# A change to a kernel

A Trainium2 kernel in Tile. Each change is traced through the code before it is run; then its result is given, and at the end why.

## The inputs

From the reference program:

~~~python
D_MODEL = 1024
BATCH = 1
SEQ = 1024
DEPTH = 1
D_RNN = D_MODEL
RNN_HEADS = 8
RNN_BLOCK = D_RNN // RNN_HEADS
RNN_CONV = 4
RG_C = 8.0
ATT_HEADS = 8
HEAD_DIM = 128
ATT_WIDTH = ATT_HEADS * HEAD_DIM
Q_BLOCK = 128
D_FF = 3 * D_MODEL
FFN_CONV = 3
EPS = 1e-6
IN_SPLITS = (D_RNN, D_RNN, ATT_WIDTH, ATT_WIDTH, ATT_WIDTH, D_MODEL, D_MODEL)
D_IN = sum(IN_SPLITS)
kernel_name = "hybrid_rglru_stickbreak_adaln_convffn"
_drawn_inputs = setup_inputs
def setup_inputs(seed: int = 0) -> dict:
    key = jax.random.key(seed)
    ks = jax.random.split(key, 24)
    n = jax.random.normal
    L, D = DEPTH, D_MODEL
    u = jax.random.uniform(ks[10], (L, D_RNN), minval=0.9, maxval=0.999)
    a0 = u ** (1.0 / RG_C)
    lam = jnp.log(a0) - jnp.log1p(-a0)
    return {
        "x": n(ks[0], (BATCH, SEQ, D), jnp.float32),
        "c": n(ks[1], (BATCH, D), jnp.float32),
        "ada_w": n(ks[2], (L, D, 6 * D), jnp.float32) * (0.5 * D ** -0.5),
        "ada_b": n(ks[3], (L, 6 * D), jnp.float32) * 0.01,
        "norm1_g": 1.0 + 0.05 * n(ks[4], (L, D), jnp.float32),
        "w_in": n(ks[5], (L, D, D_IN), jnp.float32) * D ** -0.5,
        "conv_w": n(ks[6], (L, RNN_CONV, D_RNN), jnp.float32) * RNN_CONV ** -0.5,
        "conv_b": n(ks[7], (L, D_RNN), jnp.float32) * 0.01,
        "rg_wa": n(ks[8], (L, RNN_HEADS, RNN_BLOCK, RNN_BLOCK), jnp.float32) * RNN_BLOCK ** -0.5,
        "rg_ba": n(ks[9], (L, D_RNN), jnp.float32) * 0.01,
        "rg_wx": n(ks[11], (L, RNN_HEADS, RNN_BLOCK, RNN_BLOCK), jnp.float32) * RNN_BLOCK ** -0.5,
        "rg_bx": n(ks[12], (L, D_RNN), jnp.float32) * 0.01,
        "rg_lambda": lam.astype(jnp.float32),
        "q_norm_g": 1.0 + 0.05 * n(ks[13], (L, HEAD_DIM), jnp.float32),
        "k_norm_g": 1.0 + 0.05 * n(ks[14], (L, HEAD_DIM), jnp.float32),
        "w_out": n(ks[15], (L, D, D), jnp.float32) * D ** -0.5,
        "norm2_g": 1.0 + 0.05 * n(ks[16], (L, D), jnp.float32),
        "ffn_up": n(ks[17], (L, D, 2 * D_FF), jnp.float32) * D ** -0.5,
        "ffn_conv_w": n(ks[18], (L, FFN_CONV, 2 * D_FF), jnp.float32) * FFN_CONV ** -0.5,
        "ffn_conv_b": n(ks[19], (L, 2 * D_FF), jnp.float32) * 0.01,
        "ffn_down": n(ks[20], (L, D_FF, D), jnp.float32) * D_FF ** -0.5,
    }
def setup_inputs(seed=0):
    import zlib
    import numpy as np
    out = dict(_drawn_inputs(seed))
    spreads = {}
    factors = {'ada_b': 2.856,
     'conv_b': 5.451,
     'rg_ba': 64.0,
     'rg_bx': 25.317,
     'q_norm_g': 8.0,
     'k_norm_g': 8.0,
     'ffn_conv_b': 8.0}
    for name, (base, spread) in spreads.items():
        noise = np.random.default_rng([zlib.crc32(name.encode()), seed]).standard_normal(out[name].shape)
        drawn = base * np.exp(spread * noise) if base else spread * noise
        out[name] = __import__('jax').numpy.asarray(drawn.astype(out[name].dtype))
    for name, factor in factors.items():
        out[name] = (out[name] * factor).astype(out[name].dtype)
    return out
~~~

## The kernel

This version passes the check below. Parts that the changes do not touch are left out, as marked.

~~~python
import math
from contextlib import ExitStack
import concourse.bass as bass
import concourse.tile as tile
from concourse import mybir
from concourse._compat import with_exitstack
from concourse.masks import make_identity
F32 = mybir.dt.float32
F32R = mybir.dt.float32r
I32 = mybir.dt.int32
BF16 = mybir.dt.bfloat16
AF = mybir.ActivationFunctionType
ALU = mybir.AluOpType
P = 128
S = 1024
D = 1024
NB = D // P
H2 = 512
HEADS = 8
DFF = 3072
NF = DFF // P
# ... lines 22 to 24 left out
COLS = [("g1", 8), ("cb", 8), ("ba", 8), ("bx", 8), ("lam", 8), ("g2", 8), ("gq", 1), ("gk", 1), ("cw", 32),
        ("ab", 48), ("fb", 48), ("fw", 144)]
BUFS = {"raw": 2, "wh": 4, "wl": 4, "pre": 4, "beta": 3, "sg": 4}
# ... lines 28 to 30 left out
def trunk(ctx, tc, x, x_t, c, cols, ada_t, w_in, rg_w, w_out, ffn_up, ffn_down, out):
# ... lines 32 to 35 left out
    tt = nc.vector.tensor_tensor
    stt = nc.vector.scalar_tensor_tensor
# ... lines 38 to 40 left out
    B = ctx.enter_context(tc.tile_pool(name="B", bufs=8))
    W = ctx.enter_context(tc.tile_pool(name="W", bufs=2))
    def atile(name):
        return A.tile([P, H2], F32R, tag="a", name=name)
    def btile(name):
        return B.tile([P, S], F32, tag="b", name=name)
    def lo_of(out_, full, hi_):
        return tt(out=out_, in0=full, in1=hi_.bitcast(F32), op=ALU.subtract)
    ident = cst.tile([P, P], F32, name="ident")
    make_identity(nc, ident)
    sel = W.tile([P, 4, P], F32, tag="raw", name="sel").rearrange("p k m -> p (k m)")[:, :256].rearrange("p (a b) -> p a b", a=16)
# ... lines 52 to 67 left out
    cb = one.enter_context(tc.tile_pool(name="cb", bufs=1)).tile([P, D], F32, name="cb")
    gqs = cst.tile([P, 1], F32, name="gqs")
    def rsqrt(pool, src, p, n, scale, name):
# ... lines 71 to 74 left out
        tsc(out=m, in0=src, scalar1=scale, scalar2=EPS, op0=ALU.mult, op1=ALU.add)
        tsc(out=y, in0=m.bitcast(I32), scalar1=1, scalar2=None, op0=ALU.logical_shift_right)
        tsc(out=y, in0=y, scalar1=-1.0, scalar2=float(0x5F3759DF), op0=ALU.mult, op1=ALU.add)
        cur = y.bitcast(F32)
        for _ in range(3):
            stt(out=t, in0=cur, scalar=-0.5, in1=cur, op0=ALU.mult, op1=ALU.mult)
            tt(out=t, in0=t, in1=m, op=ALU.mult)
            stt(out=r, in0=t, scalar=1.5, in1=cur, op0=ALU.add, op1=ALU.mult)
# ... lines 83 to 90 left out
    m1 = one.enter_context(tc.tile_pool(name="m1", bufs=1))
    def wsplit(w, j, n, name, ahead=AHEAD, lo_eng=None):
        kk = 4 // n
        parts = []
        with tc.high_priority(offset=ahead):
            for i in range(NB // kk):
                raw = W.tile([P, kk, n * P], F32, tag="raw", name=f"{name}r{i}", bufs=2)
                for b in range(n):
                    nc.sync.dma_start(raw[:, :, b * P:(b + 1) * P], w[j + b, :, kk * i:kk * i + kk, :])
                wh = W.tile([P, kk, n * P], F32R, tag="wh", name=f"{name}h{i}", bufs=4)
                wl = W.tile([P, kk, n * P], F32R, tag="wl", name=f"{name}l{i}", bufs=4)
                nc.scalar.copy(wh, raw)
                (lo_eng or nc.vector).tensor_tensor(out=wl, in0=raw, in1=wh.bitcast(F32), op=ALU.subtract)
                parts.append((wh, wl))
        return parts
    def dot(t, n):
        stt(out=t, in0=t, scalar=1.0, in1=cb, op0=ALU.mult, op1=ALU.mult, accum_out=mod[:, n:n + 1])
    def modulate(t, n):
        dot(t, n)
        tt(out=mod[:, n:n + 1], in0=mod[:, n:n + 1], in1=col("ab", n), op=ALU.add)
    def halves(t, hf):
        return t[:, hf * H2:(hf + 1) * H2]
    def gemm(acc, parts, hi, lo, hfs, ks=range(NB)):
        for k in ks:
            wh, wl = parts[k // 4]
            for i, (w, r) in enumerate(((wh, hi), (wh, lo), (wl, hi))):
# ... lines 117 to 121 left out
    def load_modulation(j):
        if j == 0:
            both = m1.tile([P, 2, D], F32, tag="vh", name="ada0")
# ... lines 125 to 127 left out
        elif j % 3 < 2:
            both = m1.tile([P, 2, D], F32, tag=("vh", "vl")[j % 3], name=f"ada{j}")
            nc.sync.dma_start(both, ada_t.rearrange("(n p) k -> p n k", p=P)[:, j:j + 9:8, :])
            sh, sc = both[:, 0], both[:, 1]
        else:
            sh = m1.tile([P, D], F32, tag="ah", name=f"ada{j}", bufs=2)
            sc = m1.tile([P, D], F32, tag="al", name=f"ada{8 + j}", bufs=2)
# ... lines 135 to 137 left out
    def scale_shift(j, sc, sh):
# ... lines 139 to 141 left out
        stt(out=s1[:, j:j + 1], in0=mod[:, 8 + j:9 + j], scalar=ab1[:, j:j + 1], in1=col("g1", j),
            op0=ALU.add, op1=ALU.mult)
        return tt(out=mod[:, j:j + 1], in0=mod[:, j:j + 1], in1=col("ab", j), op=ALU.add)
    def first_split(comp, rtag, htag, ltag, eng):
        parts = []
        for i in range(2):
            raw = (W if rtag == "raw" else m1).tile([P, 4, P], F32, tag=rtag, name=f"w{comp}_0r{i}", bufs=BUFS[rtag])
            nc.sync.dma_start(raw, w_in[comp * NB, :, 4 * i:4 * i + 4, :])
            wh = (W if htag == "wh" else m1).tile([P, 4, P], F32R, tag=htag, name=f"w{comp}_0h{i}", bufs=BUFS[htag])
            wl = (W if ltag == "wl" else m1).tile([P, 4, P], F32R, tag=ltag, name=f"w{comp}_0l{i}", bufs=BUFS[ltag])
            nc.scalar.copy(wh, raw)
            eng.tensor_tensor(out=wl, in0=raw, in1=wh.bitcast(F32), op=ALU.subtract)
# ... lines 154 to 169 left out
    xnT = [btile(f"xnT{j}") for j in range(NB)]
    for j in range(NB):
        nc.sync.dma_start(xnT[j], x_t[j * P:(j + 1) * P, :])
    nc.sync.dma_start(cb, c.broadcast_to((P, D)))
    ada0 = load_modulation(0)
    first_w = {3: first_split(3, "raw", "wh", "wl", nc.gpsimd)}
# ... lines 176 to 179 left out
    with tc.high_priority(offset=AHEAD):
        for j in range(NB):
            sq = m1.tile([P, S], F32, tag="y", name=f"sq{j}", bufs=2)
            if j in WHOLE:
                last = act(halves(sq, 0), halves(xnT[j], 0), AF.Square)
                tt(out=halves(sq, 1), in0=halves(xnT[j], 1), in1=halves(xnT[j], 1), op=ALU.mult)
                terms = [(tmp, sq)]
            else:
                sh = m1.tile([P, S], F32R, tag="ah", name=f"sh{j}", bufs=2)
                sl_ = m1.tile([P, S], F32R, tag="al", name=f"sl{j}", bufs=2)
# ... lines 190 to 192 left out
                else:
                    eng = nc.gpsimd if j % 2 == 0 else nc.vector
                    eng.tensor_tensor(out=sq, in0=xnT[j], in1=xnT[j], op=ALU.mult)
                lo_of(sl_, sq, sh)
                terms = [(sel2, sh), (sel2, sl_)]
            for n, (sel_, s_) in enumerate(terms):
                for t in range(NB):
                    mm(st, sel_[:, t], s_[:, t * P:(t + 1) * P], start=(j + t + n == 0),
# ... lines 201 to 207 left out
        act(t_, st, AF.Sqrt, scale=1.0 / D, bias=eps[:R2])
        tsc(out=m, in0=st, scalar1=1.0 / D, scalar2=EPS, op0=ALU.mult, op1=ALU.add)
        nc.vector.reciprocal(r, t_)
        stt(out=t_, in0=r, scalar=-0.5, in1=r, op0=ALU.mult, op1=ALU.mult)
        tt(out=t_, in0=t_, in1=m, op=ALU.mult)
        stt(out=r, in0=t_, scalar=1.5, in1=r, op0=ALU.add, op1=ALU.mult)
        nc.vector.tensor_copy(rr, r)
        split_done = lo_of(rr[32:R2], r[32:R2], rr[32:R2])
        rbs = m1.tile([P, S], F32, tag="y", name="rbs", bufs=2)
# ... lines 217 to 219 left out
        for hf in range(2):
            after = tt(out=halves(xnT[0], hf), in0=halves(xnT[0], hf), in1=rb[hf], op=ALU.mult)
            nc.scalar.copy(halves(rbs, hf), rb[hf])
# ... lines 223 to 225 left out
    for j in range(NB):
# ... lines 227 to 231 left out
        with tc.high_priority(offset=AHEAD):
            if j > 0:
                nc.gpsimd.tensor_tensor(out=xnT[j], in0=xnT[j], in1=rbs, op=ALU.mult)
            for hf in range(2):
                sl = halves(xnT[j], hf)
                hi[j][hf] = atile(f"hh{j}_{hf}")
                lo[j][hf] = atile(f"hl{j}_{hf}")
                for dst in (hi[j][hf], sl):
                    act(dst, sl, AF.Identity, bias=mod[:, j:j + 1], scale=s1[:, j:j + 1])
                last = lo_of(lo[j][hf], sl, hi[j][hf])
# ... lines 242 to 253 left out
    tt(out=ts_, in0=ts_, in1=tu, op=ALU.mult)
    tt(out=tz, in0=ts_, in1=ts_, op=ALU.mult)
    nc.vector.memset(tu, 1.0 / 17)
    for m in (15, 13, 11, 9, 7, 5, 3, 1):
        tt(out=tu, in0=tu, in1=tz, op=ALU.mult)
        nc.vector.tensor_scalar_add(tu, tu, 1.0 / m)
    tt(out=tu, in0=tu, in1=ts_, op=ALU.mult)
    tsc(out=tz, in0=lam, scalar1=-1.0, scalar2=0.0, op0=ALU.mult, op1=ALU.max)
    stt(out=sp8, in0=tu, scalar=2.0, in1=tz, op0=ALU.mult, op1=ALU.add)
# ... lines 263 to 266 left out
    dram = ctx.enter_context(tc.tile_pool(name="dr", bufs=1, space=bass.MemoryType.DRAM))
    ybd = dram.tile([HEADS, P, S], F32, name="ybd")
    gts = dram.tile([2, D], F32, name="gts")
    rkd = dram.tile([HEADS, S], F32, name="rkd")
    x2d = dram.tile([NB, P, D], F32, name="x2d")
    h2d = dram.tile([NB, P, H2], F32, name="h2d")
    yed = dram.tile([NF, P, S], F32, name="yed")
    td = dram.tile([NF, P, S], F32, name="td")
    def proj(comp, h, evac):
        parts = wsplit(w_in, comp * NB + h, 1, f"w{comp}_{h}") if h or comp not in first_acc else None
        for hf in range(2):
# ... lines 278 to 288 left out
    def squares(st, base, hf, acc, nm):
# ... lines 290 to 292 left out
        lo_of(sl_, sq, sh)
        for s_ in (sh, sl_):
            for t in range(4):
                row = base + 4 * hf + t
                mm(st, selr[:, row], s_[:, t * P:(t + 1) * P], start=(row == 0 and s_ is sh),
                   stop=(row == 15 and s_ is sl_))
    def qk(h):
# ... lines 300 to 305 left out
        qh = B.tile([P, S], F32R, tag="b", name=f"qh{h}")
        ql = B.tile([P, S], F32R, tag="b", name=f"ql{h}")
        def evac_q(hf, acc):
            act(halves(qh, hf), acc, AF.Identity, scale=gqs)
            stt(out=halves(ql, hf), in0=acc, scalar=gqs, in1=halves(qh, hf).bitcast(F32),
                op0=ALU.mult, op1=ALU.subtract)
# ... lines 312 to 314 left out
        with tc.high_priority(offset=AHEAD):
# ... lines 316 to 322 left out
            kh = B.tile([P, S], F32R, tag="b", name=f"kh{h}")
            kl = B.tile([P, S], F32R, tag="b", name=f"kl{h}")
            for hf in range(2):
                rb = m1.tile([P, H2], F32, tag="prr", name=f"rb{h}_{hf}", bufs=4)
                nc.sync.dma_start(rb, halves(rkd[h:h + 1], hf).broadcast_to((P, H2)))
                tt(out=kg[hf], in0=rb, in1=kg[hf], op=ALU.mult)
                nc.scalar.copy(halves(kh, hf), kg[hf])
                lo_of(halves(kl, hf), kg[hf], halves(kh, hf))
        return qh, ql, kh, kl, rkq
    def values(h):
        parts = wsplit(w_in, 4 * NB + h, 2, f"wv{h}")
        vh = m1.tile([P, NB, 2 * P], F32R, tag="vh", name=f"vh{h}")
        vl = m1.tile([P, NB, 2 * P], F32R, tag="vl", name=f"vl{h}")
        for tq in range(4):
            hf = tq // 2
            acc = pp.tile([P, H2], F32, tag="acc", name=f"accv{h}_{tq}", bufs=2)
            for k in range(NB):
                wh, wl = parts[k // 2]
                for t in range(2):
                    ts_ = slice((tq % 2 * 2 + t) * P, (tq % 2 * 2 + t + 1) * P)
                    for i, (r, w) in enumerate(((hi, wh), (hi, wl), (lo, wh))):
                        mm(acc[:, t * 2 * P:(t + 1) * 2 * P], r[k][hf][:, ts_], w[:, k % 2],
                           start=(k == 0 and i == 0 and t == 0),
                           stop=(k == NB - 1 and i == 2 and t == 1), skip_group_check=True)
            with tc.high_priority(offset=AHEAD):
                sl = slice(2 * tq, 2 * tq + 2)
                src = acc.rearrange("p (t d) -> p t d", t=2)
                nc.scalar.copy(vh[:, sl], src)
                lo_of(vl[:, sl], src, vh[:, sl])
        return vh, vl
    def attention(h, y, qh, ql, kh, kl, rkq, vt):
        vh, vl = vt
        d0 = (h % 2) * P
        for g in range(NB // 2):
# ... lines 357 to 359 left out
            for e in range(2):
# ... lines 361 to 364 left out
                for i in range((qb + 4) // 4 - 1, -1, -1):
                    k0 = i * H2
                    n = min(H2, wd - k0)
                    last = right is None
# ... lines 369 to 385 left out
                    nc.vector.tensor_tensor_scan(out=rev, data0=rev, data1=rev,
                                                 initial=1.0 if last else right,
                                                 op0=ALU.mult, op1=ALU.bypass)
                    right = st[:, 0:1]
                    last_tt = tt(out=beta[:, :n], in0=beta[:, :n], in1=st[:, 1:n + 1], op=ALU.mult)
# ... lines 391 to 395 left out
                    nc.scalar.copy(ah[i][:, :nk, e], src)
                    lo_of(al[i][:, :nk, e], src, ah[i][:, :nk, e])
            ada = m1.tile([P, D], F32, tag="ada", name=f"ada{h}_{g}")
# ... lines 399 to 401 left out
            py = pp.tile([P, H2], F32, tag="py", name=f"py{h}_{g}", bufs=1)
            nkb = 2 * g + 2
            for kb in range(nkb):
                e0 = 1 if kb == 2 * g + 1 else 0
                for i, (vv, aa) in enumerate(((vh, ah), (vh, al), (vl, ah))):
                    mm(py[:, e0 * P:2 * P], vv[:, kb, d0:d0 + P], aa[kb // 4][:, kb % 4, e0:2],
                       start=(kb == 0 and i == 0), stop=(kb == nkb - 1 and i == 2))
            nc.scalar.copy(y[:, 2 * g * P:(2 * g + 2) * P], py[:, :2 * P])
# ... lines 410 to 417 left out
    def gate_row(i):
# ... lines 419 to 421 left out
        row = m1.tile([P, P], F32, tag="rs_m", name=f"gt{i}r")[:NB]
        nc.vector.tensor_copy(row, ptr)
        nc.sync.dma_start(gts[i].rearrange("(t p) -> t p", p=P), row)
    for h in range(HEADS):
        y = m1.tile([P, S], F32, tag="y", name=f"yb{h}", bufs=2)
        qkh = qk(h)
        if h % 2 == 0:
            sg = gate_b(h)
            vt = values(h)
# ... lines 431 to 436 left out
        for hf in range(2):
            tt(out=halves(y, hf), in0=halves(y, hf), in1=sg[hf], op=ALU.mult)
        nc.sync.dma_start(ybd[h], y)
    early_ga = []
    for h in range(4):
        early_ga.append(btile(f"ga{h}"))
        proj(5, h, lambda hf, acc: act(halves(early_ga[-1], hf), acc, AF.Sigmoid))
    stt(out=s2, in0=mod[:, 32:40], scalar=1.0, in1=col("g2", 0, 8), op0=ALU.add, op1=ALU.mult)
# ... lines 445 to 447 left out
    def acc_tile(name):
        return fps.tile([P, S], F32, tag="acc", name=name, bufs=3)
    m3 = ctx.enter_context(tc.tile_pool(name="m3", bufs=2, side="right"))
    wo = [[None, None] for _ in range(NB)]
    with ExitStack() as both:
        wo1 = both.enter_context(tc.tile_pool(name="wo1", bufs=1))
        def wo_rows(k, tags=None):
            h_, l_ = [], []
            for hf in range(2):
                raw = W.tile([P, H2], F32, tag="raw", name=f"wor{k}_{hf}", bufs=2)
                nc.sync.dma_start(raw, w_out[k * P:(k + 1) * P, hf * H2:(hf + 1) * H2])
                for lst, nm in ((h_, "h"), (l_, "l")):
                    if tags:
                        tag, n = tags[len(h_) + len(l_)]
# ... lines 462 to 464 left out
                nc.scalar.copy(h_[hf], raw)
                lo_of(l_[hf], raw, h_[hf])
            wo[k] = (h_, l_)
        m2 = both.enter_context(tc.tile_pool(name="m2", bufs=2))
        def proj2(comp, h):
            parts = wsplit(w_in, comp * NB + h, 1, f"w{comp}_{h}")
            acc = acc_tile(f"acc{comp}_{h}")
            gemm([halves(acc, 0), halves(acc, 1)], parts, hi, lo, (0, 1))
            return acc
        def t2(tag, h, hf, dt=F32, bufs=2):
            return m2.tile([P, H2], dt, tag=tag, name=f"{tag}{h}_{hf}", bufs=bufs)
        order = [None]
        def act_next(*args, **kw):
            with tc.issue_after(order[0]) if order[0] is not None else ExitStack():
                order[0] = act(*args, **kw).ins
        def lru_head(h):
            acc = proj2(0, h)
            raw = m2.tile([P, 2, P], F32, tag="rg", name=f"rg{h}")
            nc.sync.dma_start(raw, rg_w[h])
            gh = m2.tile([P, 2, P], F32R, tag="rgh", name=f"rgh{h}")
            gl = m2.tile([P, 2, P], F32R, tag="rgl", name=f"rgl{h}")
            nc.scalar.copy(gh, raw)
            lo_of(gl, raw, gh)
            xcs = []
            with tc.high_priority(offset=AHEAD):
                for hf in range(2):
# ... lines 491 to 493 left out
                    for d in (1, 2, 3):
                        i0 = max(0, d - o)
                        stt(out=xc[:, i0:], in0=acc[:, o + i0 - d:o + H2 - d], scalar=col("cw", (3 - d) * NB + h),
                            in1=xc[:, i0:], op0=ALU.mult, op1=ALU.add)
                    xcs.append(xc)
            rs, is_ = [], []
            for hf in range(2):
                xh, xl = t2("xh", h, hf, F32R, 1), t2("xl", h, hf, F32R, 1)
                nc.gpsimd.tensor_scalar(out=xh, in0=xcs[hf], scalar1=1.0, scalar2=None, op0=ALU.mult)
                lo_of(xl, xcs[hf], xh)
                for i, (b, nm, lst) in enumerate((("ba", "r", rs), ("bx", "i", is_))):
# ... lines 505 to 508 left out
                    dst = t2(nm, h, hf)
                    act_next(dst, pg, AF.Sigmoid, bias=col(b, h))
                    lst.append(dst)
            ths = []
            for hf in range(2):
                th = t2("th", h, hf)
                act_next(th, rs[hf], AF.Tanh, scale=sp8[:, h:h + 1])
                tt(out=is_[hf], in0=is_[hf], in1=xcs[hf], op=ALU.mult)
                ths.append(th)
            return rs, is_, ths
        def lru_tail(h, rs, is_, ths):
            as_, hs = [], []
            for hf in range(2):
# ... lines 522 to 524 left out
                stt(out=th, in0=rs[hf], scalar=1.0, in1=th, op0=ALU.add, op1=ALU.mult)
                as_.append(a)
            for hf in range(2):
                act_next(ths[hf], ths[hf], AF.Sqrt)
                tt(out=is_[hf], in0=is_[hf], in1=ths[hf], op=ALU.mult)
                y = t2("hs", h, hf)
                nc.vector.tensor_tensor_scan(out=y, data0=as_[hf], data1=is_[hf],
                                             initial=0.0 if hf == 0 else hs[0][:, H2 - 1:H2],
                                             op0=ALU.mult, op1=ALU.add)
                hs.append(y)
            return hs
        def gate(comp, h, func):
            acc = proj2(comp, h)
            gs = []
            for hf in range(2):
                gs.append(t2(f"gate{comp}", h, hf))
                with tc.high_priority(offset=AHEAD):
                    act_next(gs[hf], halves(acc, hf), func)
            return gs
        gt1 = wo1.tile([P, D], F32, name="gt1", bufs=1)
        nc.sync.dma_start(gt1, gts[0:1].broadcast_to((P, D)))
        for h in range(HEADS):
            mix.append(btile(f"mix{h}"))
            nc.sync.dma_start(mix[h], ybd[h])
            head = lru_head(h)
            gelu = gate(1, h, AF.Gelu_apprx_tanh)
            hs = lru_tail(h, *head)
            ga = gate(5, h, AF.Sigmoid) if h >= len(early_ga) else [halves(early_ga[h], hf) for hf in range(2)]
            for g in (gelu, ga):
                for hf in range(2):
                    tt(out=hs[hf], in0=hs[hf], in1=g[hf], op=ALU.mult)
            for hf in range(2):
                tt(out=halves(mix[h], hf), in0=halves(mix[h], hf), in1=hs[hf], op=ALU.add)
# ... lines 558 to 561 left out
        for hf in range(2):
            for k in range(NB):
                mh[k][hf] = atile(f"mh{k}_{hf}")
                ml[k][hf] = atile(f"ml{k}_{hf}")
                nc.scalar.copy(mh[k][hf], halves(mix[k], hf))
                lo_of(ml[k][hf], halves(mix[k], hf), mh[k][hf])
                if hf == 0 and k < 4:
                    wo_rows(4 + k, [(("xh", 1), ("xl", 1), ("xc", 2), ("xc", 2)), (("r", 2), ("r", 2), ("th", 2), ("th", 2)),
                                    (("i", 2), ("i", 2), ("aa", 2), ("aa", 2)),
                                    (("gate1", 2), ("gate1", 2), ("gate5", 2), ("gate5", 2))][k])
        x2 = []
        def out_block(t):
            hf, ts_ = t // 4, slice((t % 4) * P, (t % 4 + 1) * P)
            xt = btile(f"x2_{t}")
            nc.sync.dma_start(xt, x[t * P:(t + 1) * P, :])
            acc = acc_tile(f"ao{t}")
            for k in range(NB):
                wh, wl = wo[k]
                for i, (m, w) in enumerate(((mh, wh), (mh, wl), (ml, wh))):
                    for nf in range(2):
                        mm(halves(acc, nf), m[k][hf][:, ts_], w[nf],
                           start=(k == 0 and i == 0), stop=(k == NB - 1 and i == 2))
            for nf in range(2):
                og = m2.tile([P, H2], F32, tag="hs", name=f"og{t}_{nf}")
                tt(out=og, in0=halves(acc, nf), in1=halves(gt1, nf), op=ALU.mult)
                tt(out=halves(xt, nf), in0=og, in1=halves(xt, nf), op=ALU.add)
            x2.append(xt)
            nc.sync.dma_start(x2d[t], xt)
            junk = m2.tile([P, D], BF16, tag="hs", name=f"junk2_{t}")
            ss = m3.tile([P, 1], F32, tag="ss", name=f"ss2_{t}")
            act(junk, xt, AF.Square, accum_out=ss)
            r2 = rsqrt(m3, ss, P, 1, 1.0 / D, f"r2_{t}")
            act(xt, xt, AF.Identity, scale=r2)
        def normed(hf, j, dsts):
            px = fps.tile([P, H2], F32, tag="px", name=f"px2{hf}_{j}", bufs=2)
            for u in range(4):
                nc.tensor.transpose(px[:, u * P:(u + 1) * P], x2[4 * hf + u][:, j * P:(j + 1) * P], ident)
            for dst in dsts:
                act(dst, px, AF.Identity, bias=mod[:, 24 + j:25 + j], scale=s2[:, j:j + 1])
        Bm = {n: ([None] * 4, [None] * 4) for n in range(1, 8)}
        for t in range(4):
            out_block(t)
# ... lines 604 to 614 stand in the diff
    H = ctx.enter_context(tc.tile_pool(name="H", bufs=24, reuse_waits="tile"))
    F = ctx.enter_context(tc.tile_pool(name="F", bufs=1, reuse_waits="tile"))
    fps = banks.enter_context(tc.tile_pool(name="ups", bufs=2, space=bass.MemoryType.PSUM, reuse_waits="tile"))
    def bank_tile(name):
# ... lines 619 to 653 stand in the diff
            ks = slice(k * P, (k + 1) * P)
# ... lines 655 to 667 stand in the diff
            es, bank = banks_of.pop(f)[1], bank_tile(f"e2_{f}")
            product(bank, f, 2, True, True)
            tt(out=halves(es, 0), in0=bank, in1=halves(es, 1), op=ALU.add)
# ... lines 671 to 677 stand in the diff
                cs[f, i] = btile(f"c{j}")
                act(cs[f, i], y, AF.Identity, bias=col("fb", j), scale=col("fw", 2 * 48 + j))
            else:
                stt(out=cs[f, i][:, d:], in0=y[:, :S - d], scalar=col("fw", (2 - d) * 48 + j), in1=cs[f, i][:, d:],
                    op0=ALU.mult, op1=ALU.add)
        def gate():
            act(cs[f, 0], cs[f, 0], AF.Gelu_apprx_tanh)
# ... lines 685 to 851 stand in the diff
            hf = part % 2
            if part < 2:
                nc.sync.dma_start(t, td[f][:, hf * H2:(hf + 1) * H2])
            else:
                nc.sync.dma_start(t, ffn_down[f * P:(f + 1) * P, hf * H2:(hf + 1) * H2])
                nc.gpsimd.tensor_tensor(out=t, in0=t, in1=halves(gt2, hf), op=ALU.mult)
            draws[f, part] = t
        def down_part(f, part):
            place = f % 7
            tile_ = htile if place in (1, 5, 6) else atile
            dparts[f, part] = tile_(f"d{part}h{f}"), tile_(f"d{part}l{f}")
            split(draws.pop((f, part)), *dparts[f, part])
        todo = [(f, part) for f in range(NF) for part in (0, 2, 3, 1)]
        at = [0, 0]
        def prepare(n, upto):
            for _ in range(n):
                if at[1] == len(todo) or todo[at[1]][0] >= upto:
                    return
                while at[0] < min(at[1] + 6, len(todo)):
                    down_load(*todo[at[0]])
                    at[0] += 1
                down_part(*todo[at[1]])
                at[1] += 1
        up(NF - 1, {1: [lambda: prepare(2, 1)], 2: [lambda: prepare(2, 1)], 3: [lambda: prepare(1, 2)],
                    4: [lambda: prepare(1, 2)], 5: [lambda: prepare(2, 2)], 6: [lambda: prepare(4, 3)],
# ... lines 877 to 887 stand in the diff
                for nf in nfs:
                    mm(halves(acc, nf), dparts[f, hf][a][:, ts_], dparts[f, 2 + nf][w], start=(first and i == 0),
                       stop=(last and i == 2))
        for g0 in range(0, NF, GRP):
            final = g0 + GRP == NF
            for hf in range(2):
                ts_of = range(4 * hf, 4 * hf + 4)
                accs = {t: fps.tile([P, S], F32, tag="d", name=f"ad{t}_{g0}", bufs=4) for t in ts_of}
                def close(t, cs_, acc):
                    tt(out=x2[t][:, cs_], in0=acc[:, cs_], in1=x2[t][:, cs_], op=ALU.add)
                    if final:
                        nc.sync.dma_start(out[t * P:(t + 1) * P, cs_], x2[t][:, cs_])
                if final and hf:
                    for t in ts_of:
                        for nfs in ((0, 1),) if t < NB - 2 else ((0,), (1,)):
                            for i in range(GRP):
                                block_of(accs[t], t, g0 + i, nfs, i == 0, i == GRP - 1)
# ... lines 905 to 916 stand in the diff
                            prepare(4, g0 + GRP + 1)
def lay_out(inputs):
    import numpy as np
    def blocks(w):
        return w.reshape(NB, P, -1, P).transpose(2, 1, 0, 3)
    i = {name: np.asarray(a) for name, a in inputs.items()}
    names = {"g1": "norm1_g", "cb": "conv_b", "ba": "rg_ba", "bx": "rg_bx", "lam": "rg_lambda", "g2": "norm2_g",
             "gq": "q_norm_g", "gk": "k_norm_g", "cw": "conv_w", "ab": "ada_b", "fb": "ffn_conv_b", "fw": "ffn_conv_w"}
    x = i["x"][0]
    laid = {
        "x": x,
        "x_t": x.T,
        "c": i["c"],
        "cols": np.concatenate([i[names[n]].reshape(k, P) for n, k in COLS]).T,
        "ada_t": i["ada_w"][0].T,
        "w_in": blocks(i["w_in"][0]),
        "rg_w": np.stack([i["rg_wa"][0], i["rg_wx"][0]], axis=2),
        "w_out": i["w_out"][0],
        "ffn_up": blocks(i["ffn_up"][0]),
        "ffn_down": i["ffn_down"][0],
    }
    return {name: np.ascontiguousarray(a) for name, a in laid.items()}
def kernel(**inputs):
    import concourse.bacc as bacc
    from concourse.bass_utils import run_bass_kernel_spmd
    nc = bacc.Bacc("TRN2", target_bir_lowering=False, num_devices=1, dynamic_dma_scratch_size=2048)
    arrays, args = {}, []
    for name, a in lay_out(inputs).items():
        arrays[f"in_{name}_dram"] = a
        args.append(nc.dram_tensor(f"in_{name}_dram", a.shape, mybir.dt.from_np(a.dtype), kind="ExternalInput").ap())
    args.append(nc.dram_tensor("out_0_dram", (1, S, D), F32, kind="ExternalOutput").ap())
    with tile.TileContext(nc, schedule_with_timeline_sim=True) as tc:
        trunk(tc, *args)
    r = run_bass_kernel_spmd(nc, [arrays], core_ids=[0])
    return r.results[0]["out_0_dram"]
~~~

## The check

Each version is built for the chip and then run in the instruction-level simulator with its race detector on. The run must end, and the outputs must be finite and agree with the reference within bounds. A version can fail by a data race, a semaphore race, a deadlock, NaN or inf, wrong values, a read of memory that it has not written, or a refusal by the build. The simulator fills memory that was never written with NaN and refuses most reads of bytes that still belong to an earlier tile. Tile gives a tile its slot at its first write; tiles of one tag take their slots in the order in which the code first writes them, while other ready work may be reordered; a deadlock over slots is found when the kernel is built.

## Change 1, to the kernel above

~~~diff
--- before.py
+++ after.py
@@ -604,11 +604,40 @@
         for n, j0 in ((1, 0), (2, 4)):
             for i in range(4):
                 h_, l_ = atile(f"b{n}h{i}"), atile(f"b{n}l{i}")
-                hn = m3.tile([P, H2], F32, tag="hn", name=f"hn0_{j0 + i}")
+                hn = m3.tile([P, H2], F32, tag="hn", name=f"hn0_{j0 + i}", bufs=3)
                 normed(0, j0 + i, (hn, h_))
                 lo_of(l_, hn, h_)
                 nc.sync.dma_start(h2d[j0 + i], hn)
                 Bm[n][0][i], Bm[n][1][i] = h_, l_
+        def in_turn(tag, name, dt, n_w, n_f, count={}):
+            n = count[tag] = count.get(tag, -1) + 1
+            if n % (n_w + n_f) < n_w:
+                return W.tile([P, H2], dt, tag=tag, name=name, bufs=n_w)
+            return F.tile([P, H2], dt, tag=tag, name=name, bufs=n_f)
+        def part_tiles(f, n):
+            if n == 5:
+                return [F.tile([P, H2], F32R, tag=f"x1{a}", name=f"u{a}{f}_5", bufs=2) for a in "hl"]
+            return [in_turn(f"w{a}", f"u{a}{f}_{n}", F32R, 4, 1) for a in "hl"]
+        def split(full, h_, l_):
+            nc.scalar.copy(h_, full)
+            lo_of(l_, full, h_)
+        EARLY = 6
+        ups, ys, cs, raw, banks_of = {}, {}, {}, {}, {}
+        def piece(f, row, half):
+            return ffn_up[f + NF * row, :, 4 * half:4 * half + 4, :]
+        def blk(t):
+            return t.rearrange("p (k m) -> p k m", k=4)
+        def parts_of(f, n, key):
+            h_, l_ = part_tiles(f, n)
+            split(raw[f, key], h_, l_)
+            ups[f, n] = h_, l_
+        def early_weights(f, n):
+            t = raw[f, n] = W.tile([P, H2], F32, tag="raw", name=f"e{n}_{f}", bufs=2)
+            nc.sync.dma_start(blk(t), piece(f, 0, n - 1))
+            parts_of(f, n, n)
+        for f in range(2):
+            for n in (1, 2):
+                early_weights(f, n)
         for t in range(4, NB):
             out_block(t)
     banks.close()
@@ -619,35 +648,41 @@
         return fps.tile([P, H2], F32, tag="q", name=name, bufs=6)
     def htile(name, dt=F32R):
         return H.tile([P, H2], dt, tag="h", name=name)
-    def in_turn(tag, name, dt, n_w, n_f, count={}):
-        n = count[tag] = count.get(tag, -1) + 1
-        if n % (n_w + n_f) < n_w:
-            return W.tile([P, H2], dt, tag=tag, name=name, bufs=n_w)
-        return F.tile([P, H2], dt, tag=tag, name=name, bufs=n_f)
-    def part_tiles(f, n):
-        if n == 5:
-            return [F.tile([P, H2], F32R, tag=f"x1{a}", name=f"u{a}{f}_5", bufs=2) for a in "hl"]
-        return [in_turn(f"w{a}", f"u{a}{f}_{n}", F32R, 4, 1) for a in "hl"]
-    def split(full, h_, l_):
-        nc.scalar.copy(h_, full)
-        lo_of(l_, full, h_)
-    EARLY = 6
-    ORDER = (7, 6, 2, 5, 1, 3, 4)
-    ups, ys, cs, raw, banks_of = {}, {}, {}, {}, {}
-    def piece(f, row, half):
-        return ffn_up[f + NF * row, :, 4 * half:4 * half + 4, :]
-    def blk(t):
-        return t.rearrange("p (k m) -> p k m", k=4)
+    RAWS = {"R": 3, "Q": 2, "a": 1, "d": 2}
     def load(f, key, row, half):
-        t = F.tile([P, H2], F32, tag=f"raw{key}", name=f"{key}{f}", bufs=2)
-        nc.sync.dma_start(blk(t), piece(f, row, half))
-        raw[f, key] = t
+        raw[f, key] = F.tile([P, H2], F32, tag=f"raw{key}", name=f"{key}{f}", bufs=RAWS[key])
+        nc.sync.dma_start(blk(raw[f, key]), piece(f, row, half))
     def add(f, key, row, half):
         nc.gpsimd.dma_start(blk(raw[f, key]), piece(f, row, half), accum_op=ALU.add)
-    def parts_of(f, n, key):
-        h_, l_ = part_tiles(f, n)
-        split(raw[f, key], h_, l_)
-        ups[f, n] = h_, l_
+    def x1(f):
+        parts_of(f, 5, "R")
+        add(f, "R", 0, 0)
+    def x2_(f):
+        parts_of(f, 6, "R")
+        add(f, "R", 0, 1)
+    def x3(f):
+        parts_of(f, 7, "Q")
+    def x4(f):
+        parts_of(f, 3, "R")
+    def a11(f):
+        parts_of(f, 1, "Q")
+        add(f, "Q", 1, 0)
+    def a12(f):
+        parts_of(f, 2, "a")
+    def a22(f):
+        parts_of(f, 4, "d")
+    def load_r(f):
+        load(f, "R", 1, 0)
+        add(f, "R", 1, 1)
+    def load_q(f):
+        load(f, "Q", 0, 0)
+        if f < EARLY:
+            add(f, "Q", 1, 0)
+    def load_a(f):
+        if f >= EARLY:
+            load(f, "a", 0, 1)
+    def load_d(f):
+        load(f, "d", 1, 1)
     def product(bank, f, n, first, last):
         w = ups.pop((f, n))
         for k in range(4):
@@ -655,13 +690,9 @@
             for i, (a, b) in enumerate(((0, 0), (0, 1), (1, 0))):
                 mm(bank, w[a][:, ks], Bm[n][b][k], start=(first and k == 0 and i == 0),
                    stop=(last and k == 3 and i == 2), skip_group_check=True)
-    def early_weights(f):
-        for n, key in ((1, "Q"), (2, "a")):
-            load(f, key, 0, n - 1)
-            parts_of(f, n, key)
     def early(f, n):
         if n == 1:
-            banks_of[f] = bank_tile(f"e1_{f}"), F.tile([P, S], F32, tag="es", name=f"es{f}", bufs=2)
+            banks_of[f] = bank_tile(f"e1_{f}"), F.tile([P, S], F32, tag="es", name=f"es{f}", bufs=3)
             product(banks_of[f][0], f, 1, True, True)
             nc.scalar.copy(halves(banks_of[f][1], 1), banks_of[f][0])
         else:
@@ -671,7 +702,7 @@
             nc.sync.dma_start(yed[f], es)
     def conv_steps(f):
         if f < 0:
-            return {}
+            return [[]] * 5
         def taps(i, d):
             j, y = ((f, ys[f][0]), (NF + f, ys[f][1]))[i]
             if d == 0:
@@ -685,167 +716,135 @@
         def finish():
             tt(out=cs[f, 0], in0=cs[f, 0], in1=cs[f, 1], op=ALU.mult)
             nc.sync.dma_start(td[f], cs[f, 0])
-        return {1: [lambda: taps(0, 0), lambda: taps(0, 1)], 2: [lambda: taps(0, 2), lambda: taps(1, 0), lambda: taps(1, 1)],
-                3: [lambda: taps(1, 2)], 4: [gate], 5: [finish]}
+        return [[lambda: taps(0, 0), lambda: taps(0, 1)], [lambda: taps(0, 2), lambda: taps(1, 0)],
+                [lambda: taps(1, 1)], [gate, lambda: taps(1, 2)], [finish]]
+    def begin(f):
+        if f >= NF:
+            return
+        bx = bank_tile(f"bx{f}")
+        if f < EARLY:
+            yg = btile(f"yg{f}")
+            nc.sync.dma_start(yg, yed[f])
+            product(bx, f, 6, True, False)
+            yv = F.tile([P, S], F32, tag="es", name=f"yv{f}", bufs=3)
+            tt(out=halves(yv, 0), in0=bx, in1=halves(yg, 1), op=ALU.add)
+        else:
+            yg, yv = btile(f"yg{f}"), None
+            product(bx, f, 1, True, False)
+            nc.scalar.copy(halves(yg, 1), bx)
+        begun[f] = bx, yg, yv
     def up(f, extra={}):
-        was_early = f < EARLY
-        if was_early:
-            yg = ys_early.pop(f)
-        else:
-            yg = first_bank[1]
-        yv = btile(f"yv{f}")
+        is_early = f < EARLY
+        bx, yg, yv = begun.pop(f)
+        if yv is None:
+            yv = btile(f"yv{f}")
         ys[f] = yg, yv
         p1, u, v = halves(yg, 1), halves(yv, 0), halves(yv, 1)
+        by = bank_tile(f"by{f}")
         conv_ = conv_steps(f - 1)
-        bank = {}
-        if not was_early:
-            bank["x"] = first_bank[0]
-        nxt = f + 1 < NF
-        for slot, n in enumerate(ORDER, 1):
+        if not is_early:
+            order = (7, 6, 2, 5, 0, 3, 4)
+            todo = {1: [(a12, f)], 2: [(load_q, f + 2)], 3: [(a11, f + 1)], 4: [(x4, f), (x1, f + 1)],
+                    5: [(a22, f), (load_r, f + 3), (load_a, f + 1)], 6: [(x3, f + 1), (load_d, f + 1)], 7: [(x2_, f + 1)]}
+            conv_ = dict(enumerate(conv_, 1))
+        else:
+            order = (7, 5, 0, 3, 4)
+            if f + 1 < EARLY:
+                todo = {1: [(x2_, f + 1)], 2: [(x4, f)], 3: [(a22, f)] + [(x1, f + 2)] * (f + 2 < EARLY), 4: [], 5: [(x3, f + 1)]}
+            else:
+                todo = {1: [(a11, f + 1)], 2: [(x4, f), (x1, f + 1)], 3: [(a22, f)], 4: [(x3, f + 1)], 5: [(x2_, f + 1)]}
+            todo[2] = todo[2] + [(load_q, f + 2)]
+            todo[3] = todo[3] + [(load_r, f + 3), (load_a, f + 1)]
+            todo[4] = todo[4] + [(load_d, f + 1)]
+            conv_ = dict(enumerate(conv_, 1))
+        def total(dst, bank):
+            if is_early:
+                tt(out=dst, in0=bank, in1=p1, op=ALU.add)
+            else:
+                nc.scalar.copy(dst, bank)
+        for slot, n in enumerate(order, 1):
             if n == 7:
-                bank["y"] = bank_tile(f"by{f}")
-                product(bank["y"], f, 7, True, False)
+                product(by, f, 7, True, False)
             elif n == 6:
-                if was_early:
-                    bank["x"] = bank_tile(f"bx{f}")
-                product(bank["x"], f, 6, was_early, False)
-            elif n == 2 and not was_early:
-                bank["z"] = bank_tile(f"bz{f}")
-                product(bank["z"], f, 2, True, True)
+                product(bx, f, 6, False, False)
+            elif n == 2:
+                bz = bank_tile(f"bz{f}")
+                product(bz, f, 2, True, True)
             elif n == 5:
-                product(bank["x"], f, 5, False, False)
-            elif n == 1 and nxt and f + 1 >= EARLY:
-                first_bank[:] = bank_tile(f"bx{f + 1}"), btile(f"yg{f + 1}")
-                product(first_bank[0], f + 1, 1, True, False)
+                product(bx, f, 5, False, False)
+            elif n == 0:
+                begin(f + 1)
             elif n == 3:
-                product(bank["x"], f, 3, False, True)
+                product(bx, f, 3, False, True)
             elif n == 4:
-                product(bank["y"], f, 4, False, True)
-            if slot == 1 and not was_early:
-                parts_of(f, 2, "a")
-            elif slot == 2 and f + 2 < NF:
-                load(f + 2, "Q", 0, 0)
-                if f + 2 < EARLY:
-                    add(f + 2, "Q", 1, 0)
-            elif slot == 3 and nxt and f + 1 >= EARLY:
-                parts_of(f + 1, 1, "Q")
-                add(f + 1, "Q", 1, 0)
-            elif slot == 4:
-                parts_of(f, 3, "R")
-                if nxt:
-                    parts_of(f + 1, 5, "R")
-                    add(f + 1, "R", 0, 0)
-                if f + 2 < NF:
-                    load(f + 2, "R", 1, 0)
-                    add(f + 2, "R", 1, 1)
-            elif slot == 5:
-                parts_of(f, 4, "d")
-                if nxt and f + 1 >= EARLY:
-                    load(f + 1, "a", 0, 1)
-                if f + 2 < NF:
-                    load(f + 2, "d", 1, 1)
-            elif slot == 6 and nxt:
-                parts_of(f + 1, 7, "Q")
-            elif slot == 7 and nxt:
-                parts_of(f + 1, 6, "R")
-                add(f + 1, "R", 0, 1)
+                product(by, f, 4, False, True)
+            for do, g in todo.get(slot, ()):
+                if g < NF:
+                    do(g)
             if n == 6:
-                if was_early:
-                    tt(out=u, in0=bank["x"], in1=p1, op=ALU.add)
-                else:
-                    nc.scalar.copy(u, bank["x"])
-            elif n == 2 and not was_early:
-                tt(out=halves(yg, 0), in0=bank["z"], in1=p1, op=ALU.add)
+                total(u, bx)
+            elif n == 2:
+                tt(out=halves(yg, 0), in0=bz, in1=p1, op=ALU.add)
             elif n == 5:
-                if was_early:
-                    tt(out=v, in0=bank["x"], in1=p1, op=ALU.add)
-                else:
-                    nc.scalar.copy(v, bank["x"])
-                tt(out=v, in0=bank["y"], in1=v, op=ALU.subtract)
-            elif n == 1 and nxt and f + 1 >= EARLY:
-                nc.scalar.copy(halves(first_bank[1], 1), first_bank[0])
+                total(v, bx)
+                tt(out=v, in0=by, in1=v, op=ALU.subtract)
             elif n == 3:
-                if was_early:
-                    tt(out=p1, in0=bank["x"], in1=p1, op=ALU.add)
-                else:
-                    nc.scalar.copy(p1, bank["x"])
+                total(p1, bx)
             elif n == 4:
-                tt(out=u, in0=bank["y"], in1=u, op=ALU.subtract)
+                tt(out=u, in0=by, in1=u, op=ALU.subtract)
             for do in conv_.get(slot, ()):
                 do()
             for do in extra.get(slot, ()):
                 do()
-            if slot == 4 and f + 1 < EARLY:
-                ys_early[f + 1] = btile(f"yg{f + 1}")
-                nc.sync.dma_start(ys_early[f + 1], yed[f + 1])
-    first_bank, ys_early = [None, None], {}
+    begun = {}
     b11, b12, b22 = ([htile(f"n{n}_{i}", F32) for i in range(4)] for n in (11, 12, 22))
     b21 = [F.tile([P, H2], F32, tag="raw", name=f"n21_{i}", bufs=4) for i in range(4)]
     def keep(n, i, full, tile_):
         Bm[n][0][i], Bm[n][1][i] = tile_(f"b{n}h{i}"), tile_(f"b{n}l{i}")
         split(full, Bm[n][0][i], Bm[n][1][i])
     with tc.high_priority(offset=AHEAD):
-        for f in range(2):
-            early_weights(f)
         for i in range(4):
             nc.sync.dma_start(b11[i], h2d[i])
             nc.sync.dma_start(b21[i], h2d[4 + i])
+        for f in range(3):
+            load_r(f)
+    t3 = [None] * 4
     def second_half(i):
         normed(1, i, (b12[i],))
         normed(1, 4 + i, (b22[i],))
-        tt(out=b11[i], in0=b11[i], in1=b12[i], op=ALU.subtract)
-        tt(out=b12[i], in0=b12[i], in1=b22[i], op=ALU.subtract)
-        keep(7, i, b12[i], htile)
-        t2_ = m3.tile([P, H2], F32, tag="hn", name=f"t2_{i}")
-        stt(out=t2_, in0=b22[i], scalar=-1.0, in1=b11[i], op0=ALU.mult, op1=ALU.subtract)
-        keep(6, i, t2_, atile)
-        tt(out=b21[i], in0=b21[i], in1=t2_, op=ALU.add)
+        t3[i] = m3.tile([P, H2], F32, tag="hn", name=f"t3_{i}", bufs=3)
+        tt(out=t3[i], in0=b12[i], in1=b22[i], op=ALU.subtract)
+        tt(out=b12[i], in0=b11[i], in1=b12[i], op=ALU.subtract)
+        tt(out=b11[i], in0=t3[i], in1=b11[i], op=ALU.subtract)
+        nc.gpsimd.dma_start(b21[i], b11[i], accum_op=ALU.add)
+    def early_part(q):
+        if q < 2 * EARLY:
+            early_weights(q // 2, q % 2 + 1)
+    plan = {3: [lambda: keep(7, 0, t3[0], htile)], 4: [lambda: keep(7, 1, t3[1], htile)],
+            5: [lambda: keep(7, 2, t3[2], htile), lambda: x1(0)],
+            6: [lambda: keep(7, 3, t3[3], htile), lambda: keep(6, 0, b11[0], atile), lambda: keep(6, 1, b11[1], atile)],
+            7: [lambda: keep(6, 2, b11[2], atile), lambda: keep(6, 3, b11[3], atile), lambda: keep(5, 0, b12[0], atile)],
+            8: [lambda: keep(5, 1, b12[1], atile), lambda: x2_(0), lambda: load_q(0)],
+            9: [lambda: keep(5, 2, b12[2], atile), lambda: keep(5, 3, b12[3], atile), lambda: load_d(0), lambda: x1(1)],
+            10: [lambda: keep(3, 0, b22[0], htile), lambda: keep(3, 1, b22[1], htile), lambda: x3(0), lambda: load_q(1)],
+            11: [lambda: keep(3, 2, b22[2], htile), lambda: keep(3, 3, b22[3], htile), lambda: keep(4, 0, b21[0], htile),
+                 lambda: keep(4, 1, b21[1], htile)],
+            12: [lambda: keep(4, 2, b21[2], htile), lambda: keep(4, 3, b21[3], htile)]}
     with tc.manual_schedule():
-        steps = [lambda f=f, n=n: early(f, n) for f in range(EARLY) for n in (1, 2)]
-        for s_, do in enumerate(steps):
-            do()
-            if s_ % 2 == 0 and s_ // 2 + 2 < EARLY:
-                early_weights(s_ // 2 + 2)
+        for s_ in range(2 * EARLY + 1):
+            if s_ < 2 * EARLY:
+                early(s_ // 2, s_ % 2 + 1)
+                early_part(s_ + 4)
+            else:
+                begin(0)
             if 2 <= s_ < 6:
                 second_half(s_ - 2)
-            if s_ == 5:
-                load(0, "R", 1, 0)
-                add(0, "R", 1, 1)
-            if s_ == 6:
-                for i in range(4):
-                    keep(5, i, b11[i], atile)
-            elif s_ == 7:
-                parts_of(0, 5, "R")
-                add(0, "R", 0, 0)
-                load(1, "R", 1, 0)
-                add(1, "R", 1, 1)
-                for i in range(2):
-                    keep(3, i, b22[i], htile)
-            elif s_ == 8:
-                load(0, "Q", 0, 0)
-                add(0, "Q", 1, 0)
-                for i in range(2, 4):
-                    keep(3, i, b22[i], htile)
-            elif s_ == 9:
-                for i in range(2):
-                    keep(4, i, b21[i], htile)
-                load(0, "d", 1, 1)
-                load(1, "d", 1, 1)
-            elif s_ == 10:
-                parts_of(0, 7, "Q")
-                load(1, "Q", 0, 0)
-                add(1, "Q", 1, 0)
-                for i in range(2, 4):
-                    keep(4, i, b21[i], htile)
-            elif s_ == 11:
-                parts_of(0, 6, "R")
-                add(0, "R", 0, 1)
-                ys_early[0] = btile("yg0")
-                nc.sync.dma_start(ys_early[0], yed[0])
+            for do in plan.get(s_, ()):
+                do()
         for f in range(NF - 1):
             up(f)
         dparts, draws = {}, {}
-        gt2 = F.tile([P, D], F32, tag="es", name="gt2", bufs=2)
+        gt2 = F.tile([P, D], F32, tag="es", name="gt2", bufs=3)
         nc.sync.dma_start(gt2, gts[1:2].broadcast_to((P, D)))
         def down_load(f, part):
             t = in_turn("raw", f"dn{f}_{part}", F32, 2, 4)
@@ -877,11 +876,11 @@
                     7: [lambda: prepare(4, 4)]})
         banks.close()
         fps = ctx.enter_context(tc.tile_pool(name="dps", bufs=4, space=bass.MemoryType.PSUM, reuse_waits="tile"))
-        for do in [d for s_ in conv_steps(NF - 1).values() for d in s_]:
-            do()
-        for t in range(NB):
-            x2[t] = btile(f"x3_{t}")
-            nc.sync.dma_start(x2[t], x2d[t])
+        last_conv = conv_steps(NF - 1)
+        def load_x2(ts_of):
+            for t in ts_of:
+                x2[t] = btile(f"x3_{t}")
+                nc.sync.dma_start(x2[t], x2d[t])
         def block_of(acc, t, f, nfs, first, last):
             hf, ts_ = t // 4, slice((t % 4) * P, (t % 4 + 1) * P)
             for i, (a, w) in enumerate(((0, 0), (0, 1), (1, 0))):
@@ -905,12 +904,18 @@
                             close(t, slice(nfs[0] * H2, (nfs[-1] + 1) * H2), accs[t])
                 else:
                     for i in range(GRP):
+                        if g0 == 0 and hf and i == 0:
+                            load_x2(ts_of)
                         for t in ts_of:
                             block_of(accs[t], t, g0 + i, (0, 1), i == 0, i == GRP - 1)
                             if i == GRP - 1:
                                 close(t, slice(0, S), accs[t])
                         if g0 + hf == 0:
                             prepare(4, GRP + 1)
+                            for do in last_conv[i - 1] if i else ():
+                                do()
+                            if i == 4:
+                                load_x2(ts_of)
                         elif hf == 1:
                             prepare(4, g0 + GRP + 2 + i)
                         elif i == 0:
~~~

### Trace

1. Hunks in order.
- H1: tag "hn" of m3 goes to bufs=3. `in_turn`, `part_tiles`, `split`, `early_weights` move inside the `both` block. Early weights for f=0,1 are loaded into W tag "raw" and split before `out_block(4..7)`.
- H2: F tags rawR/Q/a/d get bufs 3/2/1/2 (before: 2 each). Helpers x1…load_d are added.
- H3: "es" goes to bufs=3.
- H4: `conv_steps` returns five lists. `begin` is new; an early yv sits in tag "es". `up` is table-driven. `second_half` has new algebra, a t3 in "hn", and an accumulating DMA into b21. The early loop is driven by `plan`.
- H5: gt2 gets bufs=3. The last conv and the x2 loads move into the down loop.

2. Is F touched before it exists? `in_turn` uses F when `n % (n_w + n_f) >= n_w`. The four early calls give counts 0..3 for "wh" and "wl", all below 4, so all go to W. The fifth call, `early_part(4)`, comes after `F = ...`. The W wh slots are held by f=0,1 until `early(0,1)`; `out_block` allocates no wh, so nothing waits on them.

3. Space. es gains 4 KiB, rawR gains 2 KiB, rawa loses 2 KiB, hn gains 2 KiB: +6 KiB per partition. A's size and m3's other tags are left out, so the total cannot be formed.

4. Algebra of `second_half`.
- Old: Bm5 = b11−b12, Bm7 = b12−b22, Bm6 = −b22−b11+b12, Bm4 = b21+Bm6, Bm3 = b22.
- New: t3 = b12−b22, kept as 7. b12 := b11−b12, kept as 5. b11 := t3−b11 = b12−b22−b11, kept as 6. b21 += b11, kept as 4. b22 is kept as 3.

All five agree. The accumulate is issued from gpsimd, which the Trainium skill, "DMA: Bandwidth & Descriptors", requires, and it is fp32 to fp32. Both tiles are tracked, so `keep(4,..)` waits for it.

5. Weights, chain R: load (A21+A22), part 5, add A11, part 6, add A12, part 3.
- Early: x1(0) at s5, x2_(0) at s8, x1(1) at s9. up(0) does x2_(1), x4(0), x1(2). up(3) does x2_(4), x4(3), x1(5). up(4) does x2_(5), x4(4) and no x1.
- up(5) does a11(6), x4(5), x1(6), x3(6), x2_(6). The part order holds for every f.
- rawR has 3 slots: `load_r(f+3)` follows x4(f), which releases R(f).
- rawd: `load_d(f+1)` follows a22(f). rawa: a(f+1) is loaded after a12(f).
- rawQ: Q(f+2) is loaded after x3(f), which was done in up(f−1) or at s10. For f≥6, a11 adds A21 before x3.

6. Tag x1h, 2 slots. Parts 5(0) and 5(1) are live on entry. x1(f+2) at slot 3 follows product 5(f) at slot 2, which frees its slot.

7. wh ring of 5 (four W, one F): allocation n needs n−5 consumed earlier.
- Counts 0–11 are early parts. Step s consumes s; allocations: s0→4, …, s7→11. Allocation 5 takes W's slot from 0, which was consumed at s0.
- s8: 12 = part 6(0), needing 7 (consumed s7). s10: 13 = 7(0), needing 8. `begin(0)` consumes 12; up(0) slot 1 consumes 13.
- up(0): 14 = 6(1), 15 = 3(0), 16 = 4(0), 17 = 7(1), needing 9, 10, 11, 12. up(1): 18 needs 13; 19 needs 14 (consumed by begin(1)); 20 needs 15; 21 needs 16.
- up(4): 30 = 6(5), 31, 32, 33 = 7(5). up(5): 34 = 1(6), 35 = 3(5), 36 = 4(5), 37 = 7(6), 38 = 6(6), which needs 33, consumed at slot 1.
- up(6): 39 = 2(6) needs 34 (begin(6)); 40 = 1(7) needs 35; 41 = 3(6) needs 36; 42 = 4(6) needs 37; 43 needs 38 (slot 2); 44 needs 39 (slot 3).

Every predecessor is consumed first.

8. Tag hn, 3 slots. t3_0 is written at s2, t3_1 at s3, t3_2 at s4 and t3_3 at s5. keep(7,0) runs at s3, so t3_3 finds a free slot.

9. Tag es, 3 slots, order es0..es5, yv0..yv5, gt2. yv0 at s12 needs es3, already stored. yv(f+1) in up(f) slot 3 needs yv(f−2), last read by taps(1,2) in up(f−1) slot 4. gt2 needs yv3, long free.

10. Tag b, 8 slots. x2[0..7] fill it until `second_half(3)` at s5; yg0 comes at s12. In a late up(f), slot 2 holds yg/yv(f−1), two cs, yg/yv(f): 6 tiles. yg(f+1) at slot 5 follows the release of yg/yv(f−1).

In the down loop, yg23, yv23 and two cs are live, and the yg/yv are freed by i=4. `load_x2` at i==4 adds 4 tiles beside two cs: 6. At hf=1 four more arrive after finish.

11. PSUM "q", 6 banks, order bx(f), by, bz, bx(f+1). bx(f+1) needs a bank six back, which is closed. `start` is set on the first product of each bank: 6 for early bx, 1 for late bx, 7 for by. The early u = bx+p1 is formed in `begin` before product 5, and the tracked read orders it. Values match the old slots.

12. The extras of `up(NF - 1)` number 2+2+1+1+2+4+4 = 16 parts, f=0..3, with look-ahead loads to index 21 (f=5). td[5] exists by then.

13. Last conv: `last_conv[i-1]` runs for i=1..GRP−1, so all five lists need GRP≥6. GRP is left out. `place = f % 7` over 24 H tiles plus A holds about 7 blocks of 8 tiles, and `upto = GRP + 1` fits that with 6.
- With GRP=6, `load_x2` at i=4 precedes `close` at i=5, and finish writes td[23] at i=5. `down_load(23)` comes near g0=12 or later.
- With GRP=4, finish would never run and `close` would use stale x2 tiles. The indices 4 and 5 agree with GRP=6.

14. A slots. Bm1/Bm2 (16 tiles), keep 6 (8) and keep 5 (8) make 32, as before; mh/ml of hf=0 are released after `out_block(3)`, those of hf=1 after `out_block(7)`. In H, 12 b tiles plus keep 7 give 20 by s6. b11 frees at s6–s7 and b12 by s9. keep 3 then peaks within 24, freeing b22, and keep 4 ends at 24.

15. No fault follows from the printed lines. The open risks are the extra 6 KiB of SBUF and the unseen GRP. The riskiest new access is the accumulate into b21[i], closed by tracked ordering before `keep(4, i, b21[i], htile)`. The forecast is a pass.

Verdict before the run: it passes the check (chance of passing: 66 in 100).

### Result

The version passed the check.

## Why change 1 passed

A near version deadlocked:

~~~text
DeadlockException: Deadlock detected!
Tile x3_6_13381 (needed by I-13382, InstDMACopy from kernel.py::882) is waiting for a slot of tag 'b' of pool 'B' (bufs=8); all of that tag's slots are held by x3_0_13369, x3_1_13371, x3_2_13373, x3_3_13375, x3_4_13377, x3_5_13379, yg23_13084, yv23_13145.
If the tiles on a line above must be live at the same time, raise bufs= for their tag or give some of them another tag.
  line 948, in kernel: with tile.TileContext(nc, schedule_with_timeline_sim=True) as tc:
~~~

From that version to this one (the hunks that bear on the fault; 4 others are left out):

~~~diff
--- before.py
+++ after.py
@@ -878,7 +878,8 @@
         fps = ctx.enter_context(tc.tile_pool(name="dps", bufs=4, space=bass.MemoryType.PSUM, reuse_waits="tile"))
         last_conv = conv_steps(NF - 1)
-        for t in range(NB):
-            x2[t] = btile(f"x3_{t}")
-            nc.sync.dma_start(x2[t], x2d[t])
+        def load_x2(ts_of):
+            for t in ts_of:
+                x2[t] = btile(f"x3_{t}")
+                nc.sync.dma_start(x2[t], x2d[t])
         def block_of(acc, t, f, nfs, first, last):
             hf, ts_ = t // 4, slice((t % 4) * P, (t % 4 + 1) * P)
@@ -904,4 +905,6 @@
                 else:
                     for i in range(GRP):
+                        if g0 == 0 and hf and i == 0:
+                            load_x2(ts_of)
                         for t in ts_of:
                             block_of(accs[t], t, g0 + i, (0, 1), i == 0, i == GRP - 1)
@@ -912,4 +915,6 @@
                             for do in last_conv[i - 1] if i else ():
                                 do()
+                            if i == 4:
+                                load_x2(ts_of)
                         elif hf == 1:
                             prepare(4, g0 + GRP + 2 + i)
~~~

The tightest place is tag "b" of pool B (bufs=8) at the start of the down loop. The change moves the last conv into that loop (`last_conv[i - 1]`), so yg23 and yv23 are still live when the loop begins.

The deciding rule is the check's: tiles of one tag are first written in code order.

The near version loads all eight x3 tiles ahead of the loop. The message lists x3_0 to x3_5, yg23 and yv23 holding all 8 slots while x3_6 waits. The code closes the cycle. yg23 and yv23 are freed only by `taps`, whose `cs[f, i] = btile(f"c{j}")` comes after x3_6 and x3_7 in the tag's order. Tile found this while building, so no program resulted.

The kernel before the change also loads all eight together, but only after running every step of `conv_steps(NF - 1)`.

This version splits the loads:
- `if i == 4: load_x2(ts_of)` follows `taps(1, 2)`, the last read of yv23. yg23 was last read at i=2. Four x3 tiles plus two cs tiles make 6 slots.
- `if g0 == 0 and hf and i == 0` loads the other four after `finish` at i=5. Both cs tiles are freed once the `td` store completes, leaving 8 x3 tiles in 8 slots.

The pass is the simulator's; a chip run is not run.

The trace in hindsight. Step 10 decided it, counting 6 tiles of tag "b" at i==4 and four more after `finish`. Step 15 nevertheless ranked the accumulate into b21 as the riskiest access.

Two steps are false:
- Step 10: "x2[0..7] fill it until `second_half(3)`". `normed(0, ...)` last reads x2[0..3] before `out_block(4)`, so only x2[4..7] stay, 4 slots.
- Step 12: "look-ahead loads to index 21". With `at[1]` at 15, `at[0] < at[1] + 6` ends at index 20, still f=5.

Step 13 guessed GRP=6 and step 14 assumed A's size, both left out. The pass settles that the extra 6 KiB fit and that GRP is at least 6.

To carry over. When work that frees tiles of a tag is moved later, recount that tag's slots in code order at each allocation that now precedes it, including the tiles the moved work must itself allocate before it can free anything.
